# A change to a kernel

A Trainium2 kernel in Tile for eight cores. Each change is traced through the code before it is run; then its result is given, and at the end why.

## The inputs

From the reference program:

~~~python
D_MODEL = 1024
BATCH = 1
SEQ = 1024
DEPTH = 1
BRANCH_WIDTH = D_MODEL // 2
HEAD_DIM = 64
N_BRANCH = 4
CONV_WIDTH_A = BRANCH_WIDTH
CONV_K = 3
NSA_HEADS = BRANCH_WIDTH // HEAD_DIM
NSA_KV_GROUPS = 2
NSA_REP = NSA_HEADS // NSA_KV_GROUPS
NSA_WIDTH = NSA_HEADS * HEAD_DIM
KV_WIDTH = NSA_KV_GROUPS * HEAD_DIM
CMP_BLOCK = 32
CMP_STRIDE = 16
SLC_BLOCK = 64
SLC_TOPN = 16
WIN = 512
Q_BLOCK = 128
NEG = -1e30
FORCE = 1e6
POOL_WINDOWS = (2, 4, 8, 16)
POOL_GROUPS = len(POOL_WINDOWS)
POOL_GROUP_DIM = BRANCH_WIDTH // POOL_GROUPS
POOL_WIDTH = BRANCH_WIDTH
SGU_CHUNK = 128
SGU_GROUPS = 4
SGU_WIDTH = BRANCH_WIDTH
SGU_GROUP_DIM = SGU_WIDTH // SGU_GROUPS
D_FF = 2816
FF_CONV_K = 3
RMS_EPS = 1e-6
IN_SPLITS = (CONV_WIDTH_A, CONV_WIDTH_A, CONV_WIDTH_A, NSA_WIDTH, 6 * KV_WIDTH, 3 * NSA_HEADS,
             POOL_WIDTH, 2 * SGU_WIDTH, N_BRANCH * D_MODEL)
N_IN = sum(IN_SPLITS)
kernel_name = 'hybrid_gated_parallel_mixer'
_drawn_inputs = setup_float32
def setup_float32(seed: int = 0) -> dict:
    key = jax.random.key(0)
    k = jax.random.split(key, 20)
    f32 = jnp.float32
    nrm = lambda kk, shape: jax.random.normal(kk, shape, f32)
    L = DEPTH
    return {
        'x': nrm(k[0], (BATCH, SEQ, D_MODEL)),
        'norm1_g': 1.0 + 0.1 * nrm(k[1], (L, D_MODEL)),
        'w_in': nrm(k[2], (L, D_MODEL, N_IN)) * D_MODEL ** -0.5,
        'conv_a_w': nrm(k[3], (L, CONV_K, CONV_WIDTH_A)) * CONV_K ** -0.5,
        'qk_norm_g': 1.0 + 0.1 * nrm(k[4], (L, 4, HEAD_DIM)),
        'cmp_pe': 0.5 * nrm(k[5], (L, 2, CMP_BLOCK, HEAD_DIM)),
        'cmp_w1': nrm(k[6], (L, 2, CMP_BLOCK * HEAD_DIM, HEAD_DIM)) * (CMP_BLOCK * HEAD_DIM) ** -0.5,
        'cmp_w2': nrm(k[7], (L, 2, HEAD_DIM, HEAD_DIM)) * HEAD_DIM ** -0.5,
        'pool_w': nrm(k[8], (L, POOL_GROUPS, POOL_GROUP_DIM, POOL_GROUP_DIM)) * POOL_GROUP_DIM ** -0.5,
        'pool_scale': 1.0 + 0.1 * nrm(k[9], (L, POOL_WIDTH)),
        'sgu_norm_g': 1.0 + 0.1 * nrm(k[10], (L, SGU_WIDTH)),
        'sgu_w': nrm(k[11], (L, SGU_GROUPS, SGU_CHUNK, SGU_CHUNK)) * SGU_CHUNK ** -0.5,
        'sgu_b': 1.0 + 0.1 * nrm(k[12], (L, SGU_GROUPS, SGU_CHUNK)),
        'w_branch': nrm(k[13], (L, N_BRANCH, BRANCH_WIDTH, D_MODEL)) * BRANCH_WIDTH ** -0.5,
        'w_o': nrm(k[14], (L, D_MODEL, D_MODEL)) * D_MODEL ** -0.5,
        'norm2_g': 1.0 + 0.1 * nrm(k[15], (L, D_MODEL)),
        'w_up': nrm(k[16], (L, D_MODEL, 2 * D_FF)) * D_MODEL ** -0.5,
        'conv_ff_w': nrm(k[17], (L, FF_CONV_K, D_FF)) * FF_CONV_K ** -0.5,
        'w_down': nrm(k[18], (L, D_FF, D_MODEL)) * D_FF ** -0.5,
    }
def setup_float32(seed=0):
    import zlib
    import numpy as np
    out = dict(_drawn_inputs(seed))
    spreads = {}
    factors = {'qk_norm_g': 8.0, 'sgu_norm_g': 2.76}
    for name, (base, spread) in spreads.items():
        noise = np.random.default_rng([zlib.crc32(name.encode()), seed]).standard_normal(out[name].shape)
        drawn = base * np.exp(spread * noise) if base else spread * noise
        out[name] = __import__('jax').numpy.asarray(drawn.astype(out[name].dtype))
    for name, factor in factors.items():
        out[name] = (out[name] * factor).astype(out[name].dtype)
    return out
def setup_inputs():
    return {k: jnp.asarray(v).astype(jnp.bfloat16) for k, v in setup_float32(0).items()}
~~~

## The kernel

This version passes the check below. Parts that the changes do not touch are left out, as marked.

~~~python
import ml_dtypes
import numpy as np
from contextlib import ExitStack
from concourse import bass, mybir
from concourse.libnrt import PhysicalAddress, get_dma_mask_from_physical, logical_to_physical_core_id
F32 = mybir.dt.float32
BF = mybir.dt.bfloat16
ACT = mybir.ActivationFunctionType
OP = mybir.AluOpType
AX = mybir.AxisListType
GROUPS = [list(range(8))]
NEG = -1e30
def input_shard_spec():
    c = ("core_a", "core_b", "hbm")
    return {"conv_ff_w": (None, None, c), "conv_a_w": (None, None, c)}
def _consts():
    p = np.arange(128)[:, None]
    f = np.arange(128)[None, :]
    ident = (p == f).astype(np.float32)
    mu = np.where(f > p, NEG, 0.0)
    mut = np.where(p > f, NEG, 0.0)
    me = np.where(f <= p, NEG, 0.0)
    met = np.where(p <= f, NEG, 0.0)
    tril = (p <= f).astype(np.float32)
    t = np.arange(1024)
    n = np.arange(128)
    val = (16 * n[:, None] + 31 <= t[None, :]) & (n[:, None] < 63)
    mct = np.where(val, 0.0, NEG)
    mc = mct[:64].T.reshape(8, 128, 64).transpose(1, 0, 2).reshape(128, 512)
    main = np.concatenate([me, mu, mut, met, tril, mc, mct], axis=1)
    krows = np.zeros((3, 8, 3, 128), np.float32)
    krows[0, :, 1, :] = 1
    krows[1, :, 2, :] = 1
    aux = np.zeros((8, 128, 28), np.float32)
    aux[:, :, 0:8] = (t >= 31).astype(np.float32).reshape(8, 128).T[None]
    for c in range(8):
        w = 2 << (c // 2)
        aux[c, :, 8:11] = [w >= 4, w >= 8, w >= 16]
        aux[c, :, 11] = 1.0 / w
        aux[c, :, 12:28] = 1.0 / np.minimum(np.arange(16) + 1.0, w)
    return ident, main, krows.reshape(3, 3072), aux
def kernel(tc, ins, outs):
    nc = tc.nc
    out = outs[0]
    V, S, PE, PL = nc.vector, nc.scalar, nc.tensor, nc.gpsimd
    bf = lambda a: a.astype(ml_dtypes.bfloat16)
    ident_np, main_np, krows_np, aux_np = _consts()
    d_ident = nc.inline_tensor(bf(ident_np), name="c_ident")
    d_main = nc.inline_tensor(bf(main_np), name="c_main")
    d_krows = nc.inline_tensor(bf(krows_np), name="c_krows")
    d_kc = nc.inline_tensor(bf(np.repeat(np.array([[0.], [0.], [1.]]), 128, 1)), name="c_kc")
    d_aux = nc.inline_tensor(aux_np.reshape(1024, 28), name="c_aux")
    pid = nc.sync.partition_id()
    pidp = nc.gpsimd.partition_id()
    x2d = ins["x"][0]
    w_in = ins["w_in"][0]
    w_up = ins["w_up"][0]
    w_down = ins["w_down"][0]
    dep = mybir.DependencyInfo(mybir.DependencyClass.Sync, mybir.DependencyReason.DATA)
    wq = []
    gn = [0]
    def dma(o, i, eng=None, chain=0, after=None):
        ins_ = (eng or nc.sync).dma_start(out=o, in_=i)
        if after is not None:
            tc.add_manual_dep(ins_.ins, after.ins.name, dep, reason="behind the exchange")
        if chain:
            if len(wq) >= chain:
                tc.add_manual_dep(ins_.ins, wq[-chain].ins.name, dep, reason="throttle")
            wq.append(ins_)
        return ins_
    CH = 3
    with ExitStack() as es:
        cst = es.enter_context(tc.sbuf_pool(name="cst", bufs=1))
# ... lines 74 to 79 left out
        def mmt(nm="mm"):
            return pp.tile([128, 512], F32, name=nm, tag="mm", bufs=6)
        def tpt(nm="tp"):
            return pp.tile([128, 1024], BF, name=nm, tag="tp", bufs=1)
        xt = cst.tile([128, 1024], BF, name="xt")
        ident = cst.tile([128, 128], BF, name="ident")
        prg = cst.tile([8, 128], BF, name="prg")
        g1t = cst.tile([128, 8], F32, name="g1t")
        dma(prg[:], ins["norm1_g"][0].rearrange("(k p) -> k p", p=128), eng=nc.scalar)
        dma(ident[:], d_ident[:, :], eng=nc.scalar)
        dma(xt[:], x2d[bass.ds(pid * 128, 128), :])
        prow = cst.tile([64, 128], BF, name="prow")
        V.memset(prow[:], 0.0)
        prf = cst.tile([128, 64], F32, name="prf")
        mhalf = cst.tile([128, 8], F32, name="mhalf")
        scr = cst.tile([128, 12], F32, name="scr")
        def mark():
            with tc.issue_after(cc1.last_trigger.ins):
                gn[0] += 1
                return PL.memset(scr[:, gn[0]:gn[0] + 1], 0.0)
        PL.memset(mhalf[:], -0.5)
        def whalf(nm):
            return wp.tile([128, 2048], BF, name=nm, tag="W")
        def wcols(nm, c0, n, ch=CH, after=None):
            r = []
            for u in range(2):
                v_ = whalf("%s_%d" % (nm, u))[:, 0:4 * n].rearrange("p (k n) -> p k n", k=4)
                dma(v_, w_in[512 * u:512 * u + 512, bass.ds(c0, n) if not isinstance(c0, int) else slice(c0, c0 + n)].rearrange("(k p) n -> p k n", p=128), chain=ch, after=after)
                r += [v_[:, k, :] for k in range(4)]
            return r
        w_kva = wcols("w_kva", 2048, 512, 0)
        w_kvb = wcols("w_kvb", 2560, 280, 0)
        wac = cst.tile([128, 8, 5, 64], BF, name="wac")
        def load_wac(i, **kw):
            c0 = (512, 1024, 0, 2840)[i]
            return dma(wac[:, :, i, :], w_in[:, bass.ds((pidp if i > 1 else pid) * 64 + c0, 64)].rearrange("(k p) n -> p k n", p=128), **kw)
        load_wac(0)
        load_wac(1)
        cmain = cst.tile([128, 3 * 128 + 512 + 1024], BF, name="cmain")
        MUT, MET, TRIL = [cmain[:, i * 128:(i + 1) * 128] for i in range(3)]
        MC = cmain[:, 384:896].rearrange("p (i n) -> p i n", i=8)
        MCT = cmain[:, 896:1920]
        mk9 = cst.tile([128, 640], BF, name="mk9")
        V.memset(mk9[:], 0.0)
        aux = cst.tile([128, 28], F32, name="aux")
        anyv = aux[:, 0:8]
        R1 = cst.tile([128, 8, 262], BF, name="R1")
        R2 = cst.tile([128, 8, 384], BF, name="R2")
        H = cst.tile([128, 8, 8, 128], BF, name="H")
        TG = cst.tile([128, 8, 4, 128], BF, name="TG")
        ACr = cst.tile([128, 8, 128], BF, name="ACr")
        OB = cst.tile([128, 8, 64], BF, name="OB")
        KC = cst.tile([128, 128], BF, name="KC")
        RB = R1[:].rearrange("p r f -> p (r f)")[:, 0:2048].bitcast(F32)
        ARs = [R2[:, :, 128 * a:128 * a + 128] for a in range(3)]
        cc1 = es.enter_context(tc.collective(
            replica_groups=GROUPS, shared_outs=[R1[:], R2[:], H[:], TG[:], ACr[:], OB[:]], sems=18))
        V.memset(R2[64:128, :, :], 0.0)
        V.memset(KC[:], 0.0)
        def xchg(cc, i, dst, src, acq, **kw):
            inc = cc.remote_dma_broadcast_einops(dst, src, remote_sem=cc.sems[i], **kw)
            cc.wait_inc(cc.sems[i], inc, acquire=acq)
        A2A = dict(rearrange="R p S f -> S p R f")
        AG = dict(repeat="R p f -> S p R f")
        w1bd = wk.tile([128, 32, 128], BF, name="w1bd", tag="Pm0")
        V.memset(w1bd[0:64, :, 64:128], 0.0)
        PL.memset(w1bd[64:128, :, 0:64], 0.0)
        pe_n = cst.tile([32, 2, 64], BF, name="pe_n")
        w2t = cst.tile([128, 128], BF, name="w2t")
        V.memset(w2t[:], 0.0)
        order = [0, 2, 3, 1]
        ident2 = cst.tile([128, 128], BF, name="ident2")
        V.tensor_scalar(out=ident2[:], in0=ident[:], scalar1=2.0, scalar2=None, op0=OP.mult)
        tp = tpt()
        PE.transpose(tp[:, 0:8], prg[:], ident[0:8, 0:8])
        V.tensor_copy(g1t[:], tp[:, 0:8])
        g1 = g1t[:].unsqueeze(2)
        st = cst.tile([128, 2], F32, name="st")
        rst = cst.tile([128, 1], F32, name="rst")
        junk = wk.tile([128, 1024], BF, name="junk", tag="t2")
        S.activation(junk[:], xt[:], ACT.Square, accum_out=st[:, 0:1])
        V.tensor_scalar(out=st[:, 1:2], in0=st[:, 0:1], scalar1=1.0 / 1024, scalar2=1e-6, op0=OP.mult, op1=OP.add)
        r0pow = PL.tensor_tensor(out=rst[:], in0=st[:, 1:2], in1=mhalf[:, 0:1], op=OP.pow)
        hn = wk.tile([128, 1024], BF, name="hn", tag="t1")
        V.tensor_scalar(out=hn[:], in0=xt[:], scalar1=rst[:], scalar2=None, op0=OP.mult)
        hT = cst.tile([128, 8, 128], BF, name="hT")
        tph = pp.tile([128, 1024], BF, name="tph", tag="o", bufs=1)
        tph2 = tpt("tph2")
        for k in range(8):
            PE.transpose((tph if k < 4 else tph2)[:, k % 4 * 128:(k % 4 + 1) * 128], hn[:, k * 128:(k + 1) * 128], ident[:])
        V.tensor_tensor(out=hT[:, 0:4], in0=tph[:, 0:512].rearrange("p (k s) -> p k s", k=4),
                        in1=g1[:, 0:4].to_broadcast([128, 4, 128]), op=OP.mult)
        for k in range(4, 8):
            S.activation(hT[:, k, :], tph2[:, (k - 4) * 128:(k - 3) * 128], ACT.Copy, scale=g1t[:, k:k + 1])
# ... lines 174 to 183 left out
        hM = [hT[:, k, :] for k in range(8)]
        w_q = wcols("w_q", 1536, 512, 0, after=hsent)
        with tc.issue_after(r0pow.ins):
            for r0, src in ((8, ins["norm2_g"][0].rearrange("(k p) -> k p", p=128)),
                            (16, ins["sgu_norm_g"][0].rearrange("(k p) -> k p", p=128)),
                            (20, ins["pool_scale"][0].rearrange("(k p) -> k p", p=128))):
                dma(prow[r0:r0 + src.shape[0], :], src, eng=nc.gpsimd)
            dma(prow[32:36, 0:64], ins["qk_norm_g"][0], eng=nc.gpsimd)
            for u in range(2):
                dma(prow[36:39, 64 * u:64 * u + 64], ins["conv_a_w"][0], eng=nc.gpsimd)
        kva, kvb = mmt("kva"), mmt("kvb")
        for k in range(8):
            PE.matmul(kva[:], hM[k], w_kva[k], start=k == 0, stop=k == 7)
        cvn = wk.tile([128, 2, 2, 64], BF, name="cvn")
# ... lines 198 to 200 left out
        B1 = wk.tile([128, 8, 262], BF, name="B1", tag="B1")
        B2 = wk.tile([64, 8, 384], BF, name="B2", tag="B2")
# ... lines 203 to 206 left out
        tpc = pp.tile([128, 1024], BF, name="tpc", tag="o", bufs=1)
        for g in range(2):
            kv_end = PE.transpose(tpc[:, g * 128:(g + 1) * 128], cvn[:, g].rearrange("p i d -> p (i d)"), ident[:])
        V.tensor_copy(B1[:, 0:4, 0:128], tpc[:, 0:128].unsqueeze(1).to_broadcast([128, 4, 128]))
        V.tensor_copy(B1[:, 4:8, 0:128], tpc[:, 128:256].unsqueeze(1).to_broadcast([128, 4, 128]))
        for g in range(2):
            S.copy(B1[:, 4 * g:4 * g + 4, 128:192], kva[:, 384 + 64 * g:448 + 64 * g].unsqueeze(1).to_broadcast([128, 4, 64]))
        ge = wk.tile([128, 24], F32, name="ge")
        S.activation(ge[:], kvb[:, 256:280], ACT.Exp, scale=-1.0)
        V.tensor_scalar(out=ge[:], in0=ge[:], scalar1=1.0, scalar2=None, op0=OP.add)
        V.reciprocal(ge[:], ge[:])
        V.tensor_copy(B1[:, :, 258:261], ge[:].rearrange("p (h c) -> p h c", h=8))
        V.tensor_copy(B1[:, 0:4, 193:257], kvb[:, 128:192].unsqueeze(1).to_broadcast([128, 4, 64]))
        S.copy(B1[:, 4:8, 193:257], kvb[:, 192:256].unsqueeze(1).to_broadcast([128, 4, 64]))
        xchg(cc1, 0, R1[:], B1[:], [R1[:]], **A2A)
        a2a1 = mark()
        wm = wcols("wm", pid * 512 + 4376, 512, 0, after=a2a1)
        dma(mk9[:].rearrange("p (a f) -> p a f", f=128)[:, 0:5:4, :], d_main[:, 0:256].rearrange("p (a f) -> p a f", f=128), after=a2a1)
        dma(aux[:], d_aux[bass.ds(pid * 128, 128), :], after=a2a1)
        dma(R2[64:67, :, :], d_krows[:, :].rearrange("a (r f) -> a r f", r=8), after=a2a1)
        dma(KC[64:67, :], d_kc[:, :])
        dma(pe_n[:], ins["cmp_pe"][0].rearrange("j l d -> l j d"))
        for j in range(2):
            dma(w2t[64 * j:64 * j + 64, 64 * j:64 * j + 64], ins["cmp_w2"][0, j])
        for j in range(2):
            dma(w1bd[64 * j:64 * j + 64, :, 64 * j:64 * j + 64], ins["cmp_w1"][0, j].rearrange("(l d) f -> d l f", d=64), chain=CH, after=a2a1)
        dma(cmain[:], d_main[:, 256:2176], chain=CH, after=a2a1)
        wsv = wcols("wsv", 3864, 512, after=a2a1)
        sq = wk.tile([128, 12, 64], F32, name="sq")
        rq = cst.tile([128, 12], F32, name="rq")
        S.activation(sq[:, 8:10, :], kva[:, 256:384].rearrange("p (g d) -> p g d", g=2), ACT.Square)
        S.activation(sq[:, 10:12, :], kvb[:, 0:128].rearrange("p (g d) -> p g d", g=2), ACT.Square)
        rsq_ts, rsq_pw = [None], [None]
        def rsq(a, b):
            V.tensor_reduce(out=rq[:, a:b], in_=sq[:, a:b, :], axis=AX.X, op=OP.add)
            rsq_ts[0] = V.tensor_scalar(out=rq[:, a:b], in0=rq[:, a:b], scalar1=1.0 / 64, scalar2=1e-6, op0=OP.mult, op1=OP.add)
            with tc.issue_after(wdup.ins):
              with tc.issue_after(cc1.last_trigger.ins):
                rsq_pw[0] = PL.tensor_tensor(out=rq[:, a:b], in0=rq[:, a:b], in1=mhalf[:, 0:b - a], op=OP.pow)
        qn = wk.tile([128, 8, 64], BF, name="qn")
        kn = wk.tile([128, 4, 64], BF, name="kn")
        rsq(8, 12)
        V.tensor_tensor(out=kn[:, 0:2, :], in0=kva[:, 256:384].rearrange("p (g d) -> p g d", g=2),
                        in1=rq[:, 8:10].unsqueeze(2).to_broadcast([128, 2, 64]), op=OP.mult)
        V.tensor_tensor(out=kn[:, 2:4, :], in0=kvb[:, 0:128].rearrange("p (g d) -> p g d", g=2),
                        in1=rq[:, 10:12].unsqueeze(2).to_broadcast([128, 2, 64]), op=OP.mult)
        def q_part():
            qps = mmt("qps")
# ... lines 255 to 257 left out
            with tc.high_priority():
                S.activation(sq[:, 0:8, :], qps[:].rearrange("p (h d) -> p h d", h=8), ACT.Square)
                rsq(0, 8)
                V.tensor_tensor(out=qn[:], in0=qps[:].rearrange("p (h d) -> p h d", h=8),
                                in1=rq[:, 0:8].unsqueeze(2).to_broadcast([128, 8, 64]), op=OP.mult)
            yield
            tpq = pp.tile([128, 1024], BF, name="tpq", tag="o", bufs=1)
            for h in range(8):
                PE.transpose(tpq[0:64, h * 128:(h + 1) * 128], qn[:, h, :], ident[:])
            with tc.high_priority():
                S.activation(B2[:, 0:4, 0:128], tpq[0:64, 0:512].rearrange("p (h s) -> p h s", h=4), ACT.Copy, scale=prf[0:64, 32:33])
                V.tensor_scalar(out=B2[:, 4:8, 0:128], in0=tpq[0:64, 512:1024].rearrange("p (h s) -> p h s", h=4),
                                scalar1=prf[0:64, 32:33], scalar2=None, op0=OP.mult)
            xchg(cc1, 1, R2[0:64], B2[:], [R2[0:64]], **A2A)
            yield
        ACs = wk.tile([128, 8, 128], BF, name="ACs")
        ub = wk.tile([128, 514], F32, name="ub")
        pl = wk.tile([128, 528], F32, name="pl")
        ab = wk.tile([128, 512], F32, name="ab")
        lo, hi = slice(0, 64), slice(64, 128)
        ac_last, gate_last = [kv_end], [None]
        def br_ac():
# ... lines 280 to 283 left out
            def bp(kh):
                for hb in range(2):
                    with tc.issue_after(ac_last[0].ins):
                        for k in range(4 * kh, 4 * kh + 4):
                            m_ = PE.matmul(pbp[hb][:], wac[:, k, 2 + hb:4 + hb, :], H[:, 4 * hb:4 * hb + 4, k, :], start=k == 0, stop=k == 7)
                    ac_last[0] = m_
# ... lines 290 to 298 left out
            for hb in range(2):
                p_ca = pca[hb]
                me_, ot = (lo, hi) if hb == 0 else (hi, lo)
                ac = wk.tile([128, 512], F32, name="ac")
# ... lines 303 to 316 left out
        def mix(a_, b_, na=1, nb=1):
            for n_, _ in enumerate(a_):
                if n_ % na == na - 1:
                    for _i in range(nb):
                        next(b_, None)
        def br_ac_vec():
            t1 = wk.tile([128, 528], F32, name="t1", tag="t1")
            t2 = wk.tile([128, 528], F32, name="t2", tag="t2")
            with tc.issue_after(rsq_pw[0].ins):
                PL.tensor_add(t1[:, 1:528], pl[:, 1:528], pl[:, 0:527])
            y = wk.tile([128, 512], F32, name="ya")
            S.activation(y[:], ub[:, 0:512], ACT.Copy, scale=prf[:, 36:37])
            with tc.issue_after(rsq_ts[0].ins):
                V.scalar_tensor_tensor(out=y[:], in0=ub[:, 1:513], scalar=prf[:, 37:38], in1=y[:], op0=OP.mult, op1=OP.add)
            V.scalar_tensor_tensor(out=y[:], in0=ub[:, 2:514], scalar=prf[:, 38:39], in1=y[:], op0=OP.mult, op1=OP.add)
            yield
            for u, r_ in ((0, lo), (1, hi)):
                V.tensor_tensor(out=ACs[0:64, 4 * u:4 * u + 4, :].rearrange("p r s -> p (r s)"), in0=ab[r_], in1=y[r_], op=OP.mult)
            for a_, b_, s_, c_ in ((t2, t1, 2, 8), (t1, t2, 4, 9), (t2, t1, 8, 10)):
                n0 = 2 * s_ - 1
                V.scalar_tensor_tensor(out=a_[:, n0:528], in0=b_[:, n0 - s_:528 - s_], scalar=aux[:, c_:c_ + 1],
                                       in1=b_[:, n0:528], op0=OP.mult, op1=OP.add)
            yield
            sc_ = wk.tile([128, 16], F32, name="sc_")
            V.tensor_tensor(out=sc_[hi], in0=t2[hi, 16:32], in1=aux[hi, 12:28], op=OP.mult)
            for u, r_ in ((0, hi), (1, lo)):
                V.scalar_tensor_tensor(out=ACs[hi, 4 * u:4 * u + 4, :].rearrange("p r s -> p (r s)"), in0=t2[r_, 16:528],
                                       scalar=aux[r_, 11:12], in1=pl[r_, 16:528], op0=OP.mult, op1=OP.subtract)
            V.tensor_tensor(out=ACs[hi, 0, 0:16], in0=sc_[hi], in1=pl[hi, 16:32], op=OP.subtract)
            xchg(cc1, 3, ACr[:], ACs[:], [ACr[:]], **A2A)
            yield
        def gates(i):
            TS = wk.tile([128, 8, 2, 128], BF, name="TS%d" % i, tag="B%d" % (i + 1))
            for b in range(2):
                for hb in range(2):
                    ps = mmt("pg")
                    for k in range(8):
                        gate_last[0] = PE.matmul(ps[:], wm[k][:, (2 * i + b) * 128:(2 * i + b + 1) * 128], H[:, 4 * hb:4 * hb + 4, k, :], start=k == 0, stop=k == 7)
                        if k % 4 == 3:
                            yield
                    S.activation(TS[:, 4 * hb:4 * hb + 4, b, :], ps[:].rearrange("p (r s) -> p r s", r=4), ACT.Tanh, scale=0.5)
            xchg(cc1, 4 + i, TG[:, :, 2 * i:2 * i + 2, :].rearrange("p r b s -> p r (b s)"), TS[:].rearrange("p r b s -> p r (b s)"), [TG[:, :, 2 * i:2 * i + 2, :]], **A2A)
            yield
        def chain_(*gs):
            for g in gs:
                yield from g
        def alt(a_, b_):
            gs = [a_, b_]
            while gs:
                for g in list(gs):
                    try:
                        yield next(g)
                    except StopIteration:
                        gs.remove(g)
# ... lines 371 to 374 left out
        with tc.issue_after(ac_last[0].ins):
            PE.transpose(tp[:, 0:64], prow[:], ident[0:64, 0:64])
        V.tensor_copy(prf[:], tp[:, 0:64])
        V.tensor_scalar(out=prf[0:64, 32:33], in0=prf[0:64, 32:33], scalar1=0.125, scalar2=None, op0=OP.mult)
        V.tensor_scalar(out=prf[:, 8:16], in0=prf[:, 8:16], scalar1=0.5, scalar2=None, op0=OP.mult)
        tpk = pp.tile([128, 1024], BF, name="tpk", tag="o", bufs=1)
        with tc.issue_after(ac_last[0].ins):
            for i in range(4):
                PE.transpose(tpk[0:64, i * 128:(i + 1) * 128], kn[:, i, :], ident[:])
        for i in range(4):
            ty, g = i // 2, i % 2
            V.tensor_scalar(out=B2[:, 4 * g:4 * g + 4, 128 + 128 * ty:256 + 128 * ty],
                            in0=tpk[0:64, i * 128:(i + 1) * 128].unsqueeze(1).to_broadcast([64, 4, 128]),
                            scalar1=prf[0:64, 34 + ty:35 + ty], scalar2=None, op0=OP.mult)
        q_ = q_part()
        next(q_)
        for _ in a_:
            pass
        peT = cst.tile([128, 32], BF, name="peT")
        tpp = tpt("tpp")
        with tc.issue_after(ac_last[0].ins):
            PE.transpose(tpp[:, 0:32], pe_n[:].rearrange("l j d -> l (j d)"), ident[0:32, 0:32])
        S.copy(peT[:], tpp[:, 0:32])
        g_ = chain_(gates(0), gates(1))
# ... lines 399 to 402 left out
        poolw = cst.tile([128, 8, 128], BF, name="poolw")
        swn = cst.tile([128, 4, 128], BF, name="swn")
        bB = cst.tile([128, 4, 128], BF, name="bB")
        wsu = wcols("wsu", 3352, 512, after=a2a2)
        dma(swn[:], ins["sgu_w"][0].rearrange("g t s -> t g s"), after=a2a2)
        dma(bB[:].rearrange("p g t -> p (g t)"), ins["sgu_b"][0].rearrange("g t -> (g t)").unsqueeze(0).to_broadcast([128, 512]), after=a2a2)
        dma(poolw[64:128], ins["pool_w"][0].rearrange("g (u c) d -> c (g u) d", u=2), after=a2a2)
        hid = wk.tile([128, 64], BF, name="hid")
        def cmp_head():
# ... lines 412 to 414 left out
            peb = cst.tile([128, 2], F32, name="peb")
# ... lines 416 to 418 left out
            CT = wk.tile([128, 1024], BF, name="CT", tag="t1")
# ... lines 420 to 424 left out
            ct = wk.tile([128, 64], F32, name="ct")
            th = wk.tile([128, 64], F32, name="th")
# ... lines 427 to 431 left out
        VC = wk.tile([128, 65], BF, name="VC")
        kcs = wk.tile([64, 64], F32, name="kcs")
        rk = cst.tile([64, 2], F32, name="rk")
        kcn = wk.tile([64, 64], BF, name="kcn")
# ... lines 436 to 438 left out
        def cmp_tail():
            kvc = mmt("kvc")
            next(g_, None)
            with tc.issue_after(gate_last[0].ins):
              PE.matmul(kvc[0:63, 0:128], hid[:, 0:63], w2t[:], start=True, stop=True)
            V.tensor_copy(VC[0:63, 0:64], kvc[0:63, 64:128])
            S.activation(kcs[0:63, :], kvc[0:63, 0:64], ACT.Square, accum_out=rk[0:63, 0:1])
            V.tensor_scalar(out=rk[0:63, 1:2], in0=rk[0:63, 0:1], scalar1=1.0 / 64, scalar2=1e-6, op0=OP.mult, op1=OP.add)
            PL.tensor_tensor(out=rk[0:63, 0:1], in0=rk[0:63, 1:2], in1=mhalf[0:63, 0:1], op=OP.pow)
            V.tensor_scalar(out=kcn[0:63, :], in0=kvc[0:63, 0:64], scalar1=rk[0:63, 0:1], scalar2=None, op0=OP.mult)
            yield
            yield
            tpkc = tpt("tpkc")
            next(g_, None)
            with tc.issue_after(gate_last[0].ins):
              PE.transpose(tpkc[0:64, 0:63], kcn[0:63, :], ident[0:63, 0:63])
            V.tensor_scalar(out=KC[0:64, 0:63], in0=tpkc[0:64, 0:63], scalar1=prf[0:64, 33:34], scalar2=None, op0=OP.mult)
            yield
        OS = wk.tile([128, 8, 64], BF, name="OS")
        def qT(i):
            return R2[:, i, 0:128]
        def smax_chunk(i, typ, j0, j1, dst):
            ps = mmt("smx")
            n = (j1 - j0) * 128
            PE.matmul(ps[:, 0:n], qT(i), R2[:, j0:j1, 128 + 128 * typ:256 + 128 * typ], start=True, stop=True)
            m = mk9[:, 640 - n:640] if j1 - 1 == i else mk9[:, 0:n] if typ == 1 and j0 == i - 4 else None
            if m is None:
                V.tensor_reduce(out=dst, in_=ps[:, 0:n], axis=AX.X, op=OP.max)
            else:
                jm = wk2.tile([128, 512], BF, name="jm")
                V.tensor_tensor_reduce(out=jm[:, 0:n], in0=ps[:, 0:n], in1=m, scale=1.0, scalar=-3e38,
                                       op0=OP.add, op1=OP.max, accum_out=dst)
        pms = [None, None]
        NMXs = [None, None]
        def att_max(hb):
            pms[hb] = pm = wk2.tile([128, 4, 3, 2], F32, name="pm")
            NMXs[hb] = NMX = wk2.tile([128, 4, 67], BF, name="NMX")
            with tc.issue_after(r0pow.ins):
                PL.memset(NMX[:, :, 0:64], 0.0)
            for qi in range(4):
                i = 4 * hb + qi
                for typ in range(2):
                    lo = 0 if typ == 0 else max(0, i - 4)
                    if hb == 0:
                        smax_chunk(i, typ, lo, i + 1, pm[:, qi, typ, 0:1])
                    else:
                        mid = 4 if typ == 0 else lo + 3
                        smax_chunk(i, typ, lo, mid, pm[:, qi, typ, 0:1])
                        smax_chunk(i, typ, mid, i + 1, pm[:, qi, typ, 1:2])
                    yield
        def att_neg(hb):
            pm, NMX = pms[hb], NMXs[hb]
            nch = 1 + hb
            psc = mmt("psc")
            for qi in range(4):
                i = 4 * hb + qi
                PE.matmul(psc[:, qi * 64:(qi + 1) * 64], qT(i), KC[:, 0:64], start=True, stop=False)
                PE.matmul(psc[:, qi * 64:(qi + 1) * 64], ident[:], MC[:, i, :], start=False, stop=True)
            with tc.high_priority():
              V.tensor_reduce(out=NMX[:, :, 66:67], in_=psc[:, 0:256].rearrange("p (q n) -> p q n", q=4),
                            axis=AX.X, op=OP.max, negate=True)
              V.tensor_reduce(out=NMX[:, :, 64:66], in_=pm[:, :, 0:2, 0:nch], axis=AX.X, op=OP.max, negate=True)
            yield
            pn = mmt("pn")
            for qi in range(4):
              with tc.issue_after(gate_last[0].ins):
                PE.matmul(pn[0:67, qi * 128:(qi + 1) * 128], NMX[:, qi, :], ident[:], start=True, stop=True)
            with tc.high_priority():
              (S.copy if hb == 0 else V.tensor_copy)(R2[64:67, 4 * hb:4 * hb + 4, 0:128], pn[64:67, :].rearrange("p (q s) -> p q s", q=4))
            yield
        Pms = [None, None]
        Pcs = [None, None]
        def att_exp(hb):
            Pms[hb] = Pm = wk.tile([128, 2, 4 * hb + 4, 512], BF, name="Pm%d" % hb, tag="Pm%d" % hb)
            Pcs[hb] = Pc = wk2.tile([128, 512], BF, name="Pc")
            ps = mmt("sTc")
            PE.matmul(ps[:], KC[:], R2[:, 4 * hb:4 * hb + 4, 0:128], start=True, stop=False)
            PE.matmul(ps[:], ident[:], MCT[:, 512 * hb:512 * hb + 512], start=False, stop=True)
            S.activation(Pc[:], ps[:], ACT.Exp)
            yield
            for j in range(4 * hb + 4):
                for typ in range(2):
                    i0 = max(j, 4 * hb)
                    i1 = 4 * hb + 4 if typ == 0 else min(4 * hb + 4, j + 5)
                    if i1 <= i0:
                        continue
                    a, b = (i0 - 4 * hb) * 128, (i1 - 4 * hb) * 128
                    ps = mmt("sT")
                    masks = []
                    if i0 == j:
                        masks.append((MUT, a))
                    if typ == 1 and i1 == j + 5:
                        masks.append((MET, b - 128))
                    PE.matmul(ps[:, a:b], R2[:, j, 128 + 128 * typ:256 + 128 * typ], R2[:, i0:i1, 0:128],
                              start=True, stop=not masks)
                    for c, (m, o) in enumerate(masks):
                        PE.matmul(ps[:, o:o + 128], ident[:], m, start=False, stop=c == len(masks) - 1)
                    S.activation(Pm[:, typ, j, a:b], ps[:, a:b], ACT.Exp)
                    yield
        pv_last = [None]
        def att_pv(hb):
            Pm, Pc = Pms[hb], Pcs[hb]
            for qp in range(2):
                po = mmt("po")[:, 0:390].rearrange("p (u b d) -> p u b d", u=2, b=3)
                i0 = 4 * hb + 2 * qp
                for u in range(2):
                    i = i0 + u
                    qs = slice((2 * qp + u) * 128, (2 * qp + u + 1) * 128)
                    for typ in range(2):
                        lo = 0 if typ == 0 else max(0, i - 4)
                        for j in range(lo, i + 1):
                            PE.matmul(po[:, u, 1 + typ, :], Pm[:, typ, j, qs], R1[:, j, 128 + 65 * typ:193 + 65 * typ],
                                      start=j == lo, stop=j == i)
                    PE.matmul(po[:, u, 0, :], Pc[:, qs], VC[:], start=True, stop=True)
                    yield
                with tc.high_priority():
                    cf = wk2.tile([128, 2, 3], F32, name="cf")
                    V.reciprocal(cf[:], po[:, :, :, 64])
                    V.tensor_mul(cf[:], cf[:], Gp[:, i0:i0 + 2, :])
                    ow = wk2.tile([128, 2, 3, 64], F32, name="ow")
                    V.tensor_tensor(out=ow[:].rearrange("p u b d -> p (u b) d"),
                                    in0=po.rearrange("p u b d -> p (u b) d")[:, :, 0:64],
                                    in1=cf[:].rearrange("p u b -> p (u b)").unsqueeze(2).to_broadcast([128, 6, 64]), op=OP.mult)
                    oo = wk2.tile([128, 2, 64], F32, name="oo")
                    V.tensor_add(oo[:], ow[:, :, 0, :], ow[:, :, 1, :])
# ... lines 564 to 566 left out
        def br_d():
            tpw = tpt("tpw")
            for g in range(4):
                PE.transpose(tpw[:, g * 128:(g + 1) * 128], swn[:, g, :], ident[:])
            WT = cst.tile([128, 4, 128], BF, name="WT")
            V.tensor_tensor(out=WT[:], in0=tpw[:, 0:512].rearrange("p (g t) -> p g t", g=4),
                            in1=TRIL.unsqueeze(1).to_broadcast([128, 4, 128]), op=OP.mult)
            psv, psu = mmt("psv"), pp.tile([128, 512], F32, name="psu", tag="o", bufs=1)
            for k in range(8):
# ... lines 576 to 582 left out
            vg = wk.tile([128, 512], F32, name="vg")
            uT = wk.tile([128, 4, 128], BF, name="uT")
# ... lines 585 to 588 left out
            ms = cst.tile([128, 4], F32, name="ms")
            vsq = wk.tile([128, 512], BF, name="vsq")
# ... lines 591 to 593 left out
            vb = wk.tile([128, 512], BF, name="vb")
            V.tensor_scalar(out=vb[:], in0=vg[:], scalar1=ms[:, 2:3], scalar2=None, op0=OP.mult)
            yield
            yield
            ps = mmt("pmix")
            for g in range(4):
                PE.matmul(ps[:, g * 128:(g + 1) * 128], vb[:, g * 128:(g + 1) * 128], WT[:, g, :], start=True, stop=True)
            mx = wk.tile([128, 4, 128], F32, name="mx")
            for g in range(4):
                V.scalar_tensor_tensor(out=mx[:, g, :], in0=ps[:, g * 128:(g + 1) * 128], scalar=prf[:, 16 + g:17 + g],
                                       in1=bB[:, g, :], op0=OP.mult, op1=OP.add)
            odT = cst.tile([128, 4, 128], BF, name="odT")
# ... lines 606 to 608 left out
        def post_ac():
            oaT = cst.tile([128, 4, 128], BF, name="oaT")
            for u in range(2):
                V.tensor_copy(oaT[64 * u:64 * u + 64], ACr[0:64, u:8:2, :])
            brT[0] = oaT
            ps = mmt("pc")
            for r in range(8):
                PE.matmul(ps[:, (r // 2) * 128:(r // 2 + 1) * 128], poolw[64:128, r, :], ACr[64:128, r, :],
                          start=r % 2 == 0, stop=r % 2 == 1)
            ocT = cst.tile([128, 4, 128], BF, name="ocT")
            V.tensor_tensor(out=ocT[:], in0=ps[:].rearrange("p (g s) -> p g s", g=4),
                            in1=prf[:, 20:24].unsqueeze(2).to_broadcast([128, 4, 128]), op=OP.mult)
            brT[2] = ocT
            yield
        M = cst.tile([128, 8, 128], BF, name="M")
        Mb = cst.tile([128, 8, 128], BF, name="Mb")
        tms = cst.tile([128, 2, 4, 128], BF, name="tms")
        wbs = {}
        m3 = [None]
        def load_wb(br):
            r = []
            for u in range(2):
                v_ = whalf("wb%d%d" % (br, u))[:].rearrange("p (k n) -> p k n", k=2)
                dma(v_, ins["w_branch"][0, br, 256 * u:256 * u + 256, :].rearrange("(k p) n -> p k n", p=128), chain=CH)
                r += [v_[:, 0, :], v_[:, 1, :]]
            wbs[br] = r
# ... lines 635 to 659 left out
        for hf in range(2):
            r = []
            for u in range(2):
                v_ = whalf("wo%d%d" % (hf, u))[:].rearrange("p (k n) -> p k n", k=4)
                dma(v_, ins["w_o"][0, 512 * u:512 * u + 512, 512 * hf:512 * hf + 512].rearrange("(k p) n -> p k n", p=128), chain=CH)
                r += [v_[:, k, :] for k in range(4)]
            wo.append(r)
# ... lines 667 to 670 left out
        Gp = cst.tile([128, 8, 3], F32, name="Gp")
        V.tensor_copy(Gp[:, :, 1:3], R1[:, :, 259:261])
        V.tensor_tensor(out=Gp[:, :, 0], in0=R1[:, :, 258], in1=anyv, op=OP.mult)
# ... lines 674 to 685 left out
        obT = cst.tile([128, 4, 128], BF, name="obT")
        tpo = tpt("tpo")
        for c in range(4):
            PE.transpose(tpo[:, c * 128:(c + 1) * 128], OB[:, 2 * c:2 * c + 2, :].rearrange("p h d -> p (h d)"), ident[:])
        S.copy(obT[:, 0:2].rearrange("p c s -> p (c s)"), tpo[:, 0:256])
        S.copy(obT[:, 2:4].rearrange("p c s -> p (c s)"), tpo[:, 256:512])
# ... lines 692 to 694 left out
        wu = wf.tile([128, 8, 2, 352], BF, name="wu")
        for i in range(2):
            dma(wu[:, :, i, :], w_up[:, bass.ds(pid * 352 + 2816 * i, 352)].rearrange("(k p) n -> p k n", p=128), chain=CH)
        Hf = H[:].rearrange("p r k s -> p (r k s)")
        H2 = [Hf[:, 4096 * i:4096 * i + 4096].rearrange("p (r k s) -> p r k s", r=8, k=4) for i in range(2)]
        FO = [Hf[:, 4096 * i:4096 * i + 4096].rearrange("p (r f) -> p r f", r=8) for i in range(2)]
        for _ in chain_(merge(3, 0), merge(3, 1)):
            pass
        x2 = wf.tile([128, 1024], F32, name="x2")
        jk2 = wf.tile([128, 1024], BF, name="jk2")
        s2 = cst.tile([128, 8], F32, name="s2")
        x2T = wf.tile([128, 8, 128], BF, name="x2T")
        ones = wf.tile([128, 128], F32, name="ones")
        V.memset(ones[:], 1.0)
        t_last = [None]
        rows = [mmt("pwo0"), pp.tile([128, 512], F32, name="pwo1", tag="o", bufs=1)]
        def row_mm(hfs, i):
            for hf in hfs:
                for k in (0, 1, 4, 5) if i == 0 else (2, 3, 6, 7):
                    t_last[0] = PE.matmul(rows[hf][:], Mb[:, k, :], wo[hf][k], start=k == 0, stop=k == 7)
        with tc.issue_after(m3[0].ins):
            row_mm((0,), 0)
        for hf in range(2):
            pTs = [mmt("pT") for _ in range(2)]
            for dt_ in range(4):
                d0 = dt_ * 128
                o_ = pTs[dt_ % 2][:, dt_ // 2 * 128:dt_ // 2 * 128 + 128]
                with tc.issue_after(t_last[0].ins):
                    PE.matmul(o_, xt[:, 512 * hf + d0:512 * hf + d0 + 128], ident2[:], start=True, stop=False)
                    for k in range(8):
                        t_ = PE.matmul(o_, wo[hf][k][:, d0:d0 + 128], Mb[:, k, :], start=False, stop=k == 7)
                t_last[0] = t_
                d_i = 4 * hf + dt_
                if dt_ % 2:
                    S.activation(x2T[:, d_i, :], o_, ACT.Copy, scale=prf[:, 8 + d_i:9 + d_i])
                else:
                    V.tensor_scalar(out=x2T[:, d_i, :], in0=o_, scalar1=prf[:, 8 + d_i:9 + d_i], scalar2=None, op0=OP.mult)
            xchg(cc1, 7 + hf, H2[hf].rearrange("p r k s -> p r (k s)"),
                 x2T[:, 4 * hf:4 * hf + 4, :].rearrange("p k s -> p (k s)"), [H2[hf]], **AG)
# ... lines 734 to 743 left out
        V.tensor_scalar(out=s2[:, 3:4], in0=s2[:, 2:3], scalar1=1.0 / 1024, scalar2=1e-6, op0=OP.mult, op1=OP.add)
        with tc.issue_after(cc1.last_trigger.ins):
            PL.tensor_tensor(out=s2[:, 4:5], in0=s2[:, 3:4], in1=mhalf[:, 0:1], op=OP.pow)
        dg = wf.tile([128, 128], F32, name="dg")
        V.tensor_scalar(out=dg[:], in0=ident[:], scalar1=s2[:, 4:5], scalar2=None, op0=OP.mult)
        ps1.close()
        ps2 = es.enter_context(tc.psum_pool(name="ps2", bufs=1, reuse_waits="tile"))
        MT = ((0, 128), (128, 128), (256, 96))
        cfw = cst.tile([128, 3, 3], BF, name="cfw")
        cff = cst.tile([128, 3, 3], F32, name="cff")
        V.memset(cfw[:], 0.0)
        for a, (m0, mn) in enumerate(MT):
            dma(cfw[0:mn, a, :], ins["conv_ff_w"][0, :, m0:m0 + mn].rearrange("j p -> p j"), after=h2_sent)
        V.tensor_copy(cff[:], cfw[:])
        dn = [ps2.tile([128, 512], F32, name="dn%d" % i) for i in range(3)]
        def fmm(nm):
            return ps2.tile([128, 512], F32, name=nm, tag="fmm", bufs=5)
        banks = {}
        up_last = [None]
        def up_steps(a, hb, kh):
            m0, mn = MT[a]
            if kh == 0:
                banks[a, hb] = (fmm("fg"), fmm("fu"))
            for u in range(2):
                for k in range(4):
                    if (a, hb, kh, u, k) == (0, 1, 0, 1, 0):
                        yield
                    up_last[0] = PE.matmul(banks[a, hb][u][0:mn, :], wu[:, 4 * kh + k, u, m0:m0 + mn], H2[kh][:, 4 * hb:4 * hb + 4, k, :],
                              start=kh == 0 and k == 0, stop=kh == 1 and k == 3)
        def up_mm(*a):
            for _ in up_steps(*a):
                pass
        gss, ATs = {}, {}
        def up_tail(a, hb):
            m0, mn = MT[a]
            pg, pu = banks[a, hb]
            if hb == 0:
                gss[a] = wf.tile([128, 1026], F32, name="gs", bufs=2)
                ATs[a] = wf.tile([128, 8, 128], BF, name="AT", bufs=2)
# ... lines 783 to 786 left out
            y = wf.tile([128, 512], F32, name="fy", bufs=2)
# ... lines 788 to 790 left out
            sy = wf.tile([128, 512], F32, name="fsy", bufs=2)
# ... lines 792 to 799 left out
        with tc.issue_after(up_last[0].ins):
            PE.matmul(pr[:, 0:128], ones[:], dg[:], start=True, stop=True)
        rr = wf.tile([128, 128], F32, name="rr")
        V.tensor_copy(rr[:], pr[:, 0:128])
# ... lines 804 to 807 left out
        for a, (m0, mn) in enumerate(MT):
            r = []
            for i in range(4):
                v_ = whalf("wd%d%d" % (a, i))[:].rearrange("p (r n) -> p r n", r=2)
                dma(v_[0:mn], wd_r[m0:m0 + mn, 2 * i:2 * i + 2, :], chain=CH, after=rx_sent)
                r += [v_[:, 0, :], v_[:, 1, :]]
            wd.append(r)
# ... lines 815 to 819 left out
        for hb in range(2):
# ... lines 821 to 823 left out
        for hb in range(2):
# ... lines 825 to 833 left out
                def mask(c):
                    return get_dma_mask_from_physical(logical_to_physical_core_id(arm.logical - r + c), root.phys)
# ... lines 836 to 844 left out
        def down(i, a):
# ... lines 846 to 853 left out
            if a == 2:
                fin = wf.tile([128, n], BF, name="fin%d" % i)
# ... lines 856 to 860 left out
~~~

## The check

Each version is built for the chip and then run in the instruction-level simulator with its race detector on. The run must end, and the outputs must be finite and agree with the reference within bounds. A version can fail by a data race, a semaphore race, a deadlock, NaN or inf, wrong values, a read of memory that it has not written, or a refusal by the build. The simulator fills memory that was never written with NaN and refuses most reads of bytes that still belong to an earlier tile. Tile gives a tile its slot at its first write; tiles of one tag take their slots in the order in which the code first writes them, while other ready work may be reordered; a deadlock over slots is found when the kernel is built.

## Change 1, to the kernel above

~~~diff
--- before.py
+++ after.py
@@ -24,10 +24,15 @@
     tril = (p <= f).astype(np.float32)
     t = np.arange(1024)
     n = np.arange(128)
-    val = (16 * n[:, None] + 31 <= t[None, :]) & (n[:, None] < 63)
-    mct = np.where(val, 0.0, NEG)
-    mc = mct[:64].T.reshape(8, 128, 64).transpose(1, 0, 2).reshape(128, 512)
-    main = np.concatenate([me, mu, mut, met, tril, mc, mct], axis=1)
+    main = np.concatenate([me, mu, mut, met, tril], axis=1)
+    base = np.array([-1, 30])
+    r = np.arange(33)
+    bound = ((t - 31) // 16 - base[t // 512])[None, :]
+    qrows = (bound == r[:, None]).astype(np.float32)
+    kc = np.zeros((36, 2, 128), np.float32)
+    kc[2] = 1
+    for h in range(2):
+        kc[3:, h] = np.where((n[None, :] > base[h] + r[:, None]) | (n[None, :] > 62), NEG, 0.0)
     krows = np.zeros((3, 8, 3, 128), np.float32)
     krows[0, :, 1, :] = 1
     krows[1, :, 2, :] = 1
@@ -38,17 +43,18 @@
         aux[c, :, 8:11] = [w >= 4, w >= 8, w >= 16]
         aux[c, :, 11] = 1.0 / w
         aux[c, :, 12:28] = 1.0 / np.minimum(np.arange(16) + 1.0, w)
-    return ident, main, krows.reshape(3, 3072), aux
+    return ident, main, krows.reshape(3, 3072), aux, qrows, kc.reshape(36, 256)
 def kernel(tc, ins, outs):
     nc = tc.nc
     out = outs[0]
     V, S, PE, PL = nc.vector, nc.scalar, nc.tensor, nc.gpsimd
     bf = lambda a: a.astype(ml_dtypes.bfloat16)
-    ident_np, main_np, krows_np, aux_np = _consts()
+    ident_np, main_np, krows_np, aux_np, qrows_np, kc_np = _consts()
     d_ident = nc.inline_tensor(bf(ident_np), name="c_ident")
     d_main = nc.inline_tensor(bf(main_np), name="c_main")
     d_krows = nc.inline_tensor(bf(krows_np), name="c_krows")
-    d_kc = nc.inline_tensor(bf(np.repeat(np.array([[0.], [0.], [1.]]), 128, 1)), name="c_kc")
+    d_kc = nc.inline_tensor(bf(kc_np), name="c_kc")
+    d_qrows = nc.inline_tensor(bf(qrows_np), name="c_qrows")
     d_aux = nc.inline_tensor(aux_np.reshape(1024, 28), name="c_aux")
     pid = nc.sync.partition_id()
     pidp = nc.gpsimd.partition_id()
@@ -115,10 +121,8 @@
             return dma(wac[:, :, i, :], w_in[:, bass.ds((pidp if i > 1 else pid) * 64 + c0, 64)].rearrange("(k p) n -> p k n", p=128), **kw)
         load_wac(0)
         load_wac(1)
-        cmain = cst.tile([128, 3 * 128 + 512 + 1024], BF, name="cmain")
+        cmain = cst.tile([128, 3 * 128], BF, name="cmain")
         MUT, MET, TRIL = [cmain[:, i * 128:(i + 1) * 128] for i in range(3)]
-        MC = cmain[:, 384:896].rearrange("p (i n) -> p i n", i=8)
-        MCT = cmain[:, 896:1920]
         mk9 = cst.tile([128, 640], BF, name="mk9")
         V.memset(mk9[:], 0.0)
         aux = cst.tile([128, 28], F32, name="aux")
@@ -129,7 +133,7 @@
         TG = cst.tile([128, 8, 4, 128], BF, name="TG")
         ACr = cst.tile([128, 8, 128], BF, name="ACr")
         OB = cst.tile([128, 8, 64], BF, name="OB")
-        KC = cst.tile([128, 128], BF, name="KC")
+        KC = cst.tile([128, 2, 128], BF, name="KC")
         RB = R1[:].rearrange("p r f -> p (r f)")[:, 0:2048].bitcast(F32)
         ARs = [R2[:, :, 128 * a:128 * a + 128] for a in range(3)]
         cc1 = es.enter_context(tc.collective(
@@ -224,13 +228,14 @@
         dma(mk9[:].rearrange("p (a f) -> p a f", f=128)[:, 0:5:4, :], d_main[:, 0:256].rearrange("p (a f) -> p a f", f=128), after=a2a1)
         dma(aux[:], d_aux[bass.ds(pid * 128, 128), :], after=a2a1)
         dma(R2[64:67, :, :], d_krows[:, :].rearrange("a (r f) -> a r f", r=8), after=a2a1)
-        dma(KC[64:67, :], d_kc[:, :])
+        dma(KC[64:100].rearrange("p h n -> p (h n)"), d_kc[:, :], after=a2a1)
+        dma(R2[67:100, :, 0:128], d_qrows[:, :].rearrange("a (r f) -> a r f", r=8), after=a2a1)
         dma(pe_n[:], ins["cmp_pe"][0].rearrange("j l d -> l j d"))
         for j in range(2):
             dma(w2t[64 * j:64 * j + 64, 64 * j:64 * j + 64], ins["cmp_w2"][0, j])
         for j in range(2):
             dma(w1bd[64 * j:64 * j + 64, :, 64 * j:64 * j + 64], ins["cmp_w1"][0, j].rearrange("(l d) f -> d l f", d=64), chain=CH, after=a2a1)
-        dma(cmain[:], d_main[:, 256:2176], chain=CH, after=a2a1)
+        dma(cmain[:], d_main[:, 256:640], chain=CH, after=a2a1)
         wsv = wcols("wsv", 3864, 512, after=a2a1)
         sq = wk.tile([128, 12, 64], F32, name="sq")
         rq = cst.tile([128, 12], F32, name="rq")
@@ -452,7 +457,7 @@
             next(g_, None)
             with tc.issue_after(gate_last[0].ins):
               PE.transpose(tpkc[0:64, 0:63], kcn[0:63, :], ident[0:63, 0:63])
-            V.tensor_scalar(out=KC[0:64, 0:63], in0=tpkc[0:64, 0:63], scalar1=prf[0:64, 33:34], scalar2=None, op0=OP.mult)
+            V.tensor_scalar(out=KC[0:64, :, 0:63], in0=tpkc[0:64, 0:63].unsqueeze(1).to_broadcast([64, 2, 63]), scalar1=prf[0:64, 33:34], scalar2=None, op0=OP.mult)
             yield
         OS = wk.tile([128, 8, 64], BF, name="OS")
         def qT(i):
@@ -492,8 +497,7 @@
             psc = mmt("psc")
             for qi in range(4):
                 i = 4 * hb + qi
-                PE.matmul(psc[:, qi * 64:(qi + 1) * 64], qT(i), KC[:, 0:64], start=True, stop=False)
-                PE.matmul(psc[:, qi * 64:(qi + 1) * 64], ident[:], MC[:, i, :], start=False, stop=True)
+                PE.matmul(psc[:, qi * 64:(qi + 1) * 64], qT(i), KC[:, hb, 0:64], start=True, stop=True)
             with tc.high_priority():
               V.tensor_reduce(out=NMX[:, :, 66:67], in_=psc[:, 0:256].rearrange("p (q n) -> p q n", q=4),
                             axis=AX.X, op=OP.max, negate=True)
@@ -512,8 +516,7 @@
             Pms[hb] = Pm = wk.tile([128, 2, 4 * hb + 4, 512], BF, name="Pm%d" % hb, tag="Pm%d" % hb)
             Pcs[hb] = Pc = wk2.tile([128, 512], BF, name="Pc")
             ps = mmt("sTc")
-            PE.matmul(ps[:], KC[:], R2[:, 4 * hb:4 * hb + 4, 0:128], start=True, stop=False)
-            PE.matmul(ps[:], ident[:], MCT[:, 512 * hb:512 * hb + 512], start=False, stop=True)
+            PE.matmul(ps[:], KC[:, hb], R2[:, 4 * hb:4 * hb + 4, 0:128], start=True, stop=True)
             S.activation(Pc[:], ps[:], ACT.Exp)
             yield
             for j in range(4 * hb + 4):
~~~

### Trace

1. Hunks in order.
   - `_consts`: drops `val`, `mct`, `mc`; `main` shrinks to 5 × 128 = 640 columns; adds `base`, `bound`, `qrows` [33, 1024] and `kc` [36, 2, 128], returned as [36, 256].
   - `kernel` head: `d_kc` takes `kc_np`; `d_qrows` is new.
   - `cmain` shrinks to 384 columns; the views `MC` and `MCT` go.
   - `KC` grows from [128, 128] to [128, 2, 128].
   - DMAs: `KC[64:100]` replaces `KC[64:67]`, now with `after=a2a1`; a new one fills `R2[67:100, :, 0:128]`; the `cmain` load reads `d_main[:, 256:640]`.
   - `cmp_tail`: the write to `KC[0:64, :, 0:63]` covers both halves.
   - `att_neg` and `att_exp`: each mask matmul goes, and the remaining one reads `KC[:, hb, ...]` with `start=True, stop=True`.

2. Constant table. `main` is me, mu, mut, met, tril. `mk9` reads columns 0:256, and `cmain` reads 256:640, which is mut, met, tril, matching `MUT, MET, TRIL`. No printed line still names `MC` or `MCT`. `(t - 31) // 16` and `base[t // 512]` both have length 1024; `bound` is [1, 1024], and against `r[:, None]` it gives [33, 1024]. `kc[3:, h]` is [33, 128], as is its right side. Shapes close.

3. Does the new mask equal the old one for t >= 31? The old rule allows n <= (t-31)//16 with n < 63.
   - t = 31: quotient 0, base -1, bound 1. Row 1 masks n > 0, so n = 0 survives.
   - t = 511: quotient 30, bound 31. Row 31 masks n > 30.
   - t = 512: quotient 30, base 30, bound 0. Row 0 of the second half masks n > 30.
   - t = 1023: quotient 62, bound 32, the last of the 33 rows. It masks n > 62.

   Each agrees, and `n > 62` masks 63 to 127 in every row. Exactly one row matches per t, so one NEG is added.

4. Do partitions line up? KC rows 64 to 66 receive kc[0:3] = 0, 0, 1, as before; rows 67 to 99 receive kc[3:36]. R2 rows 67 to 99 receive qrows 0 to 32. `KC[64:100]` holds 36 partitions of 256 elements, matching `d_kc`. `R2[67:100, :, 0:128]` holds [33, 8, 128], matching the rearranged `d_qrows`, with t = 128r + f. Query block i uses half hb = i // 4, the same as t // 512. Start partition 67 belongs to a DMA whose partition is dim 0, so the SBUF rule on partitions is kept.

5. Do the new rows leak into the other scores? `smax_chunk` and `att_exp` contract all 128 partitions of `qT(i)` with R2 columns 128 and up. Rows 67 to 127 there come from `V.memset(R2[64:128, :, :], 0.0)`, and the new DMA touches columns 0:128 only. The products are 1 × 0, so those scores are unchanged. The negated maxima go to `R2[64:67, ...]` only, leaving the indicator rows alone.

6. Is every byte written before its read? `V.memset(KC[:], 0.0)` covers both halves, including columns 63 to 127 of rows 0:64 and rows 100 to 127. The R2 memset precedes both R2 DMAs in the code; these are local accesses that Tile orders by overlap, and the same tracking holds the score matmuls behind the DMAs. The remote exchange of `B2` targets `R2[0:64]`, disjoint partitions. The later rewrite of rows 64:67 does not overlap the DMA of rows 67:100.

7. Could `after=a2a1` close a cycle? `a2a1` is a Pool memset issued after the trigger of the first `A2A` exchange, and neighbouring sync DMAs already carry it. Neither that exchange nor `B1` depends on KC or on R2 rows 67 and above. No new pool tag appears, so no slot order changes.

8. Early queries, t = 15 to 30. Bound is 0 and row 0 masks n > -1, all columns. `psc` is about -1e30 everywhere; the negated maximum is the bf16 form of 1e30, exactly the opposite of the mask. Previously the mask arrived in a second accumulating matmul; now s, +1e30 and -1e30 share one contraction. Would s survive and overflow Exp? Rows 0 to 63 carry s; row 66 adds +1e30 and row 67 adds -1e30. Summed in row order, s is absorbed before the cancellation, giving 0 and Exp 1. Only an order that cancels the large terms first would keep s, and nothing printed indicates that.

9. t = 0 to 14: the quotient is -2, so bound is -1 and no qrow matches. These queries are not masked at all. Does that yield a wrong value? `anyv` is `t >= 31`, and `V.tensor_tensor(out=Gp[:, :, 0], ..., in1=anyv, op=OP.mult)` zeroes their compressed branch. The remaining concern is finiteness, since inf × 0 would be NaN.

10. Finiteness for those queries. `psc` covers columns 0 to 63, and for these queries column 63 is 0 because KC rows 0 to 63 are zero there, no qrow matches and R2 rows 64 to 66 are still 0 in the query columns, so the maximum is at least 0. In `sTc` columns 63 to 127 give 0 minus the maximum, at most about 0; the others are at most the bf16 rounding of the maximum above 0. Exp cannot overflow.
    Could the denominator reach 0, making `V.reciprocal(cf[:], po[:, :, :, 64])` infinite? If column 63's zero sets the maximum, all 63 real scores would have to lie far below it, around -88 or lower. With norm gains of 8 and the 0.125 scale, scores spread by roughly 64, so the largest of 63 is well above that in all likelihood. The other initial values of `VC` are on left-out lines; the old kernel already multiplied all 128 rows of it by Pc.

11. Engine legality. The `cmp_tail` write is VectorE, PSUM to SBUF, with a step-0 broadcast of `tpkc[0:64, 0:63]` to [64, 2, 63], one PSUM input. `KC[:, hb]` is a [128, 128] bf16 stationary operand, and `KC[:, hb, 0:64]` a 64-column moving one.

12. PSUM flags. In `psc` four matmuls share one bank, each with `start=True, stop=True` on its own 64 columns. The Trainium skill's PSUM page says `first_mm` clears bits, not data, over the bank. No later matmul accumulates onto any of these columns, so the values stand. `sTc` is one 512-column matmul in one bank. The waits removed with the mask matmuls concerned `cmain`, whose remaining readers carry their own dependences.

13. Space. `cmain` loses 1536 bf16 columns and KC gains 128 per partition, a net saving.

14. Weighing. No ordering, shape or legality fault appears. The riskiest new access is the contraction over `R2[67:100]`; it is closed by the R2 memset for the key columns and the new DMA for the query columns. The unmasked t < 15 queries are closed by `anyv`, with a finite denominator expected. The forecast is a pass, with residual risk in NaN or inf from steps 8 and 10.

Verdict before the run: it passes the check (chance of passing: 85 in 100).

### Result

The version produced NaN or inf.

~~~text
concourse.bass_interp.WorkerFailure: Worker process crashed during simulation: 1 (exit code 1), 2 (exit code 1), 3 (exit code 1), 4 (exit code 1), 5 (exit code 1), 6 (exit code 1), 7 (exit code 1), 8 (exit code 1)
Worker 1 raised bass_rust.NonfiniteError: dt.float32@sTc_660_set:[[512, 128], [1, 512]]_acted has 69 nonfinite elements, 0.10528564453125%
(The other workers' errors are in this exception's `raised`, and on stderr.)
~~~

## Trying a fix

The message names worker 1's activation output for `sTc`, 512 by 128 elements, with 69 nonfinite; no half is named. Queries t = 15 to 30 select row 0, which masks every column, so `psc` is about -1e30 and `NMX` hands back +1e30. `PE.matmul(ps[:], KC[:, hb], ...)` then sums s, +1e30 and -1e30 in one contraction. Step 8 trusted row order to absorb s. Likely another summing order cancels the large terms first, leaving s, unbounded by any maximum, and `ACT.Exp` overflows above about 88. With s spread near 64, 16 × 63 scores give roughly this count. Formerly the mask came in a second matmul. The `bound` line sets this off. A repair must leave every query a live column; `anyv` discards t < 31 anyway, so clamping t there suffices, covering t < 15 too.

~~~diff
--- before.py
+++ after.py
@@ -28,5 +28,5 @@
     base = np.array([-1, 30])
     r = np.arange(33)
-    bound = ((t - 31) // 16 - base[t // 512])[None, :]
+    bound = ((np.maximum(t, 31) - 31) // 16 - base[t // 512])[None, :]
     qrows = (bound == r[:, None]).astype(np.float32)
     kc = np.zeros((36, 2, 128), np.float32)
~~~

Queries t = 0 to 31 all select row 1, so column 0 stays live. The maximum is its own score, its Exp is near 1 apart from bf16 rounding, and the other columns underflow to 0, which also keeps the denominator away from 0. No query cancels 1e30 against -1e30 any more. Later bounds, shapes, space and ordering are unchanged. The remaining risk is a second fault behind `sTc`, such as a race or wrong values in later stages. Chance of passing: 92 in 100.

The patched version passed the check.

The run confirms that the clamp removes the overflow in `sTc`. It does not show in which order the terms were summed, and the patched version was not run on a chip. The patch cures the fault and gives up nothing; row 0 of half 0 goes unused. "A repair must leave every query a live column" is too strong: a separate mask matmul would also do. The denominator rests on left-out `VC` lines.

## Why change 1 failed

The deciding rule is fp32 arithmetic, applied to the code: a small score added to 1e30 is lost, but it survives if 1e30 and -1e30 cancel first, and nothing printed fixes the order inside one contraction. Before the change, s + 1e30 was rounded in PSUM before the second matmul added -1e30, leaving 0.

Nothing here was run on a chip, and harm there is not ruled out: the Trainium skill's TensorE page describes partial sums that pass along the array, but it states no exact order.

The trace in hindsight. Step 8 reached the exact place and asked the right question, then closed it with "Summed in row order, s is absorbed before the cancellation" and "nothing printed indicates that" for any other order. The row order was assumed. The deleted pair, `start=True, stop=False` followed by `start=False, stop=True`, was what forced the rounding between in the printed code.

Step 10 estimated that scores spread by roughly 64 but used it only for t below 15. Applied to step 8, it puts roughly one in twelve of the 1008 scores above 88, and each of those gives inf where s survives.

Step 12 checked the flags of the merged matmuls but not the intermediate rounding that went with them.

To carry over. When a mask of -1e30 and a maximum of +1e30 move from two accumulating matmuls into one contraction, treat the summing order as unknown, and check the rows where every column is masked with the small score left over.
